# A change to a kernel

A Trainium2 kernel in Tile. Each change is traced through the code before it is run; then its result is given, and at the end why.

## The inputs

From the reference program:

~~~python
D_MODEL = 1024
BATCH = 1
SEQ = 1024
DEPTH = 1
GRID_W = 64
CTX_LEN = 256
LRU_WIDTH = 1024
LRU_HEADS = 8
LRU_HEAD_DIM = LRU_WIDTH // LRU_HEADS
LRU_C = 8.0
CONV_WIDTH = 4
CONV_PAD_LEFT = 2
CONV_PAD_RIGHT = CONV_WIDTH - 1 - CONV_PAD_LEFT
FOURIER_WIDTH = 512
FOURIER_GROUPS = 4
FOURIER_GROUP_DIM = FOURIER_WIDTH // FOURIER_GROUPS
N_BRANCHES = 2
IN_COLS = 2 * LRU_WIDTH + FOURIER_WIDTH + N_BRANCHES * D_MODEL
D_FF = 4 * D_MODEL
N_MOD = 6
EPS = 1e-6
POS_MAX_PERIOD = 10000.0
kernel_name = "hybrid_rglru_fnet_dit_block"
_drawn_inputs = setup_inputs
def setup_inputs(seed: int = 0) -> dict:
    key = jax.random.key(seed)
    ks = jax.random.split(key, 24)
    f32 = jnp.float32
    nrm = lambda k, shape, fan_in: jax.random.normal(k, shape, f32) * (fan_in ** -0.5)
    u = jax.random.uniform(ks[12], (DEPTH, 2, LRU_WIDTH), f32, minval=0.9, maxval=0.999)
    s = u ** (1.0 / LRU_C)
    lam = jnp.log(s) - jnp.log1p(-s)
    return {
        "x": jax.random.normal(ks[0], (BATCH, SEQ, D_MODEL), f32),
        "c": jax.random.normal(ks[1], (BATCH, D_MODEL), f32),
        "ctx": jax.random.normal(ks[2], (BATCH, CTX_LEN, D_MODEL), f32),
        "c_ctx": jax.random.normal(ks[3], (D_MODEL,), f32),
        "w_mod": nrm(ks[4], (DEPTH, D_MODEL, N_MOD * D_MODEL), D_MODEL),
        "b_mod": 0.01 * jax.random.normal(ks[5], (DEPTH, N_MOD * D_MODEL), f32),
        "g_mix": 1.0 + 0.05 * jax.random.normal(ks[6], (DEPTH, D_MODEL), f32),
        "w_in": nrm(ks[7], (DEPTH, D_MODEL, IN_COLS), D_MODEL),
        "conv_w": nrm(ks[8], (DEPTH, CONV_WIDTH, LRU_WIDTH), CONV_WIDTH),
        "conv_b": 0.01 * jax.random.normal(ks[9], (DEPTH, LRU_WIDTH), f32),
        "w_a": nrm(ks[10], (DEPTH, 2, LRU_HEADS, LRU_HEAD_DIM, LRU_HEAD_DIM), LRU_HEAD_DIM),
        "b_a": 0.01 * jax.random.normal(ks[11], (DEPTH, 2, LRU_WIDTH), f32),
        "w_x": nrm(ks[13], (DEPTH, 2, LRU_HEADS, LRU_HEAD_DIM, LRU_HEAD_DIM), LRU_HEAD_DIM),
        "b_x": 0.01 * jax.random.normal(ks[14], (DEPTH, 2, LRU_WIDTH), f32),
        "lam": lam,
        "w_lru_out": nrm(ks[15], (DEPTH, LRU_WIDTH, D_MODEL), LRU_WIDTH),
        "w_f_out": nrm(ks[16], (DEPTH, FOURIER_WIDTH, D_MODEL), FOURIER_WIDTH),
        "w_out": nrm(ks[17], (DEPTH, D_MODEL, D_MODEL), D_MODEL),
        "g_mlp": 1.0 + 0.05 * jax.random.normal(ks[18], (DEPTH, D_MODEL), f32),
        "w1": nrm(ks[19], (DEPTH, D_MODEL, D_FF), D_MODEL),
        "w2": nrm(ks[20], (DEPTH, D_FF, D_MODEL), D_FF),
        "g_final": 1.0 + 0.05 * jax.random.normal(ks[21], (D_MODEL,), f32),
    }
def setup_inputs(seed=0):
    import zlib
    import numpy as np
    out = dict(_drawn_inputs(seed))
    spreads = {}
    factors = {'conv_b': 4.135, 'b_a': 55.934, 'b_x': 22.208}
    for name, (base, spread) in spreads.items():
        noise = np.random.default_rng([zlib.crc32(name.encode()), seed]).standard_normal(out[name].shape)
        drawn = base * np.exp(spread * noise) if base else spread * noise
        out[name] = __import__('jax').numpy.asarray(drawn.astype(out[name].dtype))
    for name, factor in factors.items():
        out[name] = (out[name] * factor).astype(out[name].dtype)
    return out
~~~

## The kernel

This version passes the check below.

~~~python
import math
from contextlib import ExitStack, contextmanager
import numpy as np
import concourse.bass as bass
import concourse.tile as tile
from concourse import mybir
from concourse._compat import with_exitstack
from concourse.masks import make_identity
F32 = mybir.dt.float32
F32R = mybir.dt.float32r
BF16 = mybir.dt.bfloat16
I32 = mybir.dt.int32
AF = mybir.ActivationFunctionType
ALU = mybir.AluOpType
P = 128
D = 1024
T = 1024
TC = 256
TL = T + TC
KT = 8
FF = 4096
HB = 512
NK = 258
PAGE = 1032
EPS = 1e-6
PRIO = 600
GC0 = math.sqrt(2.0 / math.pi)
GC1 = GC0 * 0.044715
V_C, V_CC, V_GMIX, V_GMLP, V_CW, V_CB, V_BA, V_BX, V_LAM = 0, 8, 16, 24, 32, 64, 72, 88, 104
V_SH1, V_SC1, V_SH2, V_SC2 = 120, 128, 136, 144
NV = 152
WIN_UY, WIN_UF, WIN_GA, WIN_GB = 8, 16, 20, 28
def f32(ap):
    return ap.bitcast(F32)
@with_exitstack
def block_kernel(es: ExitStack, tc: tile.TileContext, a, out):
    nc = tc.nc
    V, S, PE = nc.vector, nc.scalar, nc.tensor
    dma = nc.sync.dma_start
    const = es.enter_context(tc.tile_pool(name="const", bufs=1))
    wp = es.enter_context(tc.tile_pool(name="wp", bufs=3))
    sm = es.enter_context(tc.tile_pool(name="sm", bufs=4))
    pg = es.enter_context(tc.tile_pool(name="pg", bufs=24))
    psum = es.enter_context(tc.tile_pool(name="psum", bufs=3, space=bass.MemoryType.PSUM))
    dram = es.enter_context(tc.tile_pool(name="dram", bufs=1, space=bass.MemoryType.DRAM))
    uid = [0]
    def nm(s):
        uid[0] += 1
        return f"{s}_{uid[0]}"
    def page(shape, dt=F32, pool=None, tag="s"):
        return (pool or pg).tile(shape, dt, tag=tag, name=nm("pg"))
    def mm_ps():
        return psum.tile([P, 1024], F32, tag="mm", name=nm("mm"))
    def sm_ps():
        return psum.tile([P, HB], F32, tag="sm", name=nm("smp"), bufs=2)
    def wr_tile():
        return wp.tile([P, 1024], F32, tag="wr", name=nm("wr"))
    def tiny(w, dt=F32):
        return sm.tile([P, 32], dt, tag="tiny", name=nm("tiny"), bufs=12)[:, 0:w]
    def split(src, hi, lo):
        return S.activation(hi, src, AF.Copy), V.tensor_tensor(lo, src, f32(hi), ALU.subtract)
    @contextmanager
    def after(*ops):
        with ExitStack() as st:
            for o in ops:
                st.enter_context(tc.issue_after(o.ins))
            yield
    class Stream:
        def __init__(self, items):
            self.items, self.raw, self.done, self.i = items, [], [], 0
        def take(self, prio=PRIO):
            if prio is not None:
                with tc.high_priority(offset=prio):
                    self.ahead()
            w = self.done[self.i]
            self.done[self.i] = None
            self.i += 1
            return w
        def ahead(self, split_to=None, load_to=None):
            while len(self.raw) < min(self.i + 4 if load_to is None else load_to, len(self.items)):
                src, shape = self.items[len(self.raw)]
                r = wr_tile()[:, 0:shape[1] * shape[2]]
                dma(r, src)
                self.raw.append(r)
            while len(self.done) < min(self.i + 3 if split_to is None else split_to, len(self.items)):
                j = len(self.done)
                r, shape = self.raw[j], self.items[j][1]
                h, l = (wp.tile([P, 1024], F32R, tag=t, name=nm(t), bufs=n)[:, 0:shape[1] * shape[2]]
                        for t, n in (("wh", 3), ("wl", 3)))
                if shape[1] == 5:
                    V.tensor_tensor(r[:, 256:512], r[:, 0:256], r[:, 256:512], ALU.add)
                    V.scalar_tensor_tensor(r[:, 0:256], r[:, 0:256], 2.0, r[:, 256:512], ALU.mult, ALU.subtract)
                split(r, h, l)
                self.done.append([t.rearrange("p (a b) -> p a b", b=shape[2]) for t in (h, l)])
    W8 = (P, KT, P)
    order = [(a["win"][WIN_UF + g], W8) for g in range(4)]
    order += [(a["win"][WIN_GA + m], W8) for m in range(KT - 1)]
    order += [(a["win"][0], W8), (a["win"][WIN_GA + KT - 1], W8)]
    for h in range(KT):
        order.append((a["wg"][h], (P, 4, P)))
        if h + 1 < KT:
            order.append((a["win"][h + 1], W8))
        order += [(a["win"][WIN_UY + h], W8), (a["wf"][h], (P, 5, P)), (a["win"][WIN_GB + h], W8)]
    order += [(a["wlo"][m], W8) for m in range(KT)]
    order += [(a["w1"][f], W8) for f in range(FF // P)]
    weights = Stream(order)
    def passes(w, x):
        return ((w[0], x[0]), (w[0], x[1]), (w[1], x[0]))
    ident = const.tile([P, P], F32, name="ident")
    make_identity(nc, ident)
    ones = const.tile([P, P], F32, name="ones")
    V.memset(ones, 1.0)
    eps = const.tile([P, 1], F32, name="eps")
    V.memset(eps, EPS)
    pv = const.tile([P, NV], F32, name="pv")
    half = const.tile([P, 48], F32, name="half")
    def col(i, t=pv):
        return t[:, i:i + 1]
    def prep_vectors():
        for r0, n in ((0, 120), (120, 32)):
            raw = wp.tile([P, 1024], F32, tag="wr", name=nm("wr"))[:, 0:P]
            dma(raw[0:n], a["vecs"][r0:r0 + n])
            ps = sm_ps()
            PE.transpose(ps[:, 0:n], raw[0:n], ident[0:n, 0:n])
            V.tensor_copy(pv[:, r0:r0 + n], ps[:, 0:n])
        t = tiny(16)
        S.activation(t, pv[:, 0:16], AF.Tanh, scale=0.5)
        V.scalar_tensor_tensor(t, t, 1.0, pv[:, 0:16], ALU.add, ALU.mult)
        V.tensor_scalar(silu, t, 0.5, None, ALU.mult)
        V.tensor_scalar(half[:, 0:32], pv[:, V_BA:V_BA + 32], 0.5, None, ALU.mult)
        t2 = tiny(16)
        V.tensor_scalar(t2[:, 0:8], pv[:, V_SC1:V_SC1 + 8], 1.0, None, ALU.add)
        V.tensor_tensor(gb[:, 0:8], t2[:, 0:8], pv[:, V_GMIX:V_GMIX + 8], ALU.mult)
        V.tensor_scalar(t2[:, 8:16], pv[:, V_SC2:V_SC2 + 8], 1.0, None, ALU.add)
        V.tensor_tensor(gb[:, 8:16], t2[:, 8:16], pv[:, V_GMLP:V_GMLP + 8], ALU.mult)
    silu = const.tile([P, 16], F32, name="silu")
    gb = const.tile([P, 16], F32, name="gb")
    lneg = const.tile([P, 16], F32, name="lneg")
    lhalf = const.tile([P, 16], F32, name="lhalf")
    def prep_lam():
        lam = pv[:, V_LAM:V_LAM + 16]
        ab, z, d, s2, acc = tiny(16), tiny(16), tiny(16), tiny(16), tiny(16)
        V.scalar_tensor_tensor(ab, lam, -1.0, lam, ALU.mult, ALU.max)
        S.activation(z, ab, AF.Exp, scale=-1.0)
        V.tensor_scalar(d, z, 2.0, None, ALU.add)
        V.reciprocal(d, d)
        V.tensor_tensor(z, z, d, ALU.mult)
        V.tensor_tensor(s2, z, z, ALU.mult)
        V.tensor_scalar(acc, s2, 1.0 / 17, 1.0 / 15, ALU.mult, ALU.add)
        for k in (13, 11, 9, 7, 5, 3, 1):
            V.tensor_tensor(acc, acc, s2, ALU.mult)
            V.tensor_scalar(acc, acc, 1.0 / k, None, ALU.add)
        V.tensor_tensor(acc, acc, z, ALU.mult)
        V.tensor_scalar(d, lam, -1.0, 0.0, ALU.mult, ALU.max)
        V.scalar_tensor_tensor(acc, acc, 2.0, d, ALU.mult, ALU.add)
        V.tensor_scalar(lneg, acc, -4.0, None, ALU.mult)
        V.tensor_scalar(lhalf, acc, -2.0, None, ALU.mult)
    def rstd(ss):
        r = tiny(ss.shape[1])
        S.activation(r, ss, AF.Sqrt, scale=1.0 / D, bias=eps)
        V.reciprocal(r, r)
        return r
    def square_sum(src, dst):
        j = sm.tile([P, 1024], BF16, tag="jk", name=nm("jk"), bufs=2)
        S.activation(j[:, 0:src.shape[1]], src, AF.Square, accum_out=dst)
    ga_d = dram.tile([KT, P, T], F32, name="ga_d")
    z_d = dram.tile([KT, P, T], F32, name="z_d")
    gt_d = dram.tile([2, D], F32, name="gt_d")
    gyb_d = dram.tile([KT, P, T], F32, name="gyb_d")
    mod = const.tile([P, 64], F32, name="mod")
    M_SH1, M_GS1, M_SHC, M_GSC, M_SH2, M_GS2 = 0, 8, 16, 24, 32, 40
    def gemv_load(kp, new):
        wm = [new([P, 2, 4 * P]) for _ in range(4)]
        for i in range(4):
            dma(wm[i], a["wm0"][kp, :, 2 * i:2 * i + 2, :])
        return wm
    def gemv_acc(wm, which, acc=None, ks=range(KT)):
        if acc is None:
            acc = sm.tile([P, 4 * P], F32, tag="acc", name=nm("acc"), bufs=2)
        for k in ks:
            sc = col(8 * which + k, silu)
            w = wm[k // 2][:, k % 2, :]
            if k == 0:
                V.tensor_scalar(acc, w, sc, None, ALU.mult)
            else:
                V.scalar_tensor_tensor(acc, w, sc, acc, ALU.mult, ALU.add)
        return acc
    def gemv_cols(kp, which, acc, ps=None):
        ps = sm_ps() if ps is None else ps
        for j in range(4):
            PE.matmul(ps[:, j:j + 1], acc[:, P * j:P * (j + 1)], ones[:, 0:1], start=True, stop=True)
        b, kt = (M_SH1, M_SHC)[which] + 2 * kp, 2 * kp
        d = mod[:, b + 8:b + 10]
        V.tensor_tensor(mod[:, b:b + 2], ps[:, 0:4:2], pv[:, V_SH1 + kt:V_SH1 + kt + 2], ALU.add)
        V.tensor_tensor(d, ps[:, 1:4:2], pv[:, V_GMIX + kt:V_GMIX + kt + 2], ALU.mult)
        V.tensor_tensor(d, d, gb[:, kt:kt + 2], ALU.add)
    class Gemvs:
        def __init__(self):
            self.order, self.k, self.acc = [1, 2, 0, 3], 0, None
        def steps(self, n, last=None):
            if self.k == KT:
                self.reduce()
            with after(*([last] if last else [])):
                for k in range(self.k, self.k + n):
                    if k == 0:
                        self.acc = wr_tile()
                    w = wr_tile()
                    dma(w, a["wm1"][k, :, self.order[0] * D:(self.order[0] + 1) * D])
                    if k == 0:
                        V.tensor_scalar(self.acc, w, col(k, silu), None, ALU.mult)
                    else:
                        V.scalar_tensor_tensor(self.acc, w, col(k, silu), self.acc, ALU.mult, ALU.add)
                    self.k = k + 1
        def reduce(self):
            c0 = self.order.pop(0)
            self.k = 0
            if c0 in (0, 3):
                self.rows(c0 // 3)
            else:
                self.cols(c0)
        def rows(self, i):
            br = wr_tile()
            dma(br, a["brow"][i].partition_broadcast(P))
            for h in range(2):
                s = slice(h * HB, (h + 1) * HB)
                ps = sm_ps()
                PE.matmul(ps, ones, self.acc[:, s], start=True, stop=True)
                V.tensor_tensor(br[:, s], br[:, s], ps, ALU.add)
            dma(gt_d[i:i + 1], br[0:1])
        def cols(self, c0):
            ps = sm_ps()
            for k in range(KT):
                PE.matmul(ps[:, k:k + 1], self.acc[:, k * P:(k + 1) * P], ones[:, 0:1], start=True, stop=True)
            if c0 == 1:
                V.tensor_tensor(mod[:, M_SH2:M_SH2 + 8], ps[:, 0:8], pv[:, V_SH2:V_SH2 + 8], ALU.add)
            else:
                d = mod[:, M_GS2:M_GS2 + 8]
                V.tensor_tensor(d, ps[:, 0:8], pv[:, V_GMLP:V_GMLP + 8], ALU.mult)
                V.tensor_tensor(d, d, gb[:, 8:16], ALU.add)
    gv = Gemvs()
    hT = [[page([P, T], F32R) for _ in range(2)] for _ in range(KT)]
    hC, ab = [], []
    a64 = const.tile([P, 2, 2, NK], F32R, tag="gt", name="a64")
    def lat_mm(ps, w, k):
        for i, (l, r) in enumerate(passes(w, hT[k])):
            for h in range(2):
                PE.matmul(ps[:, h * HB:(h + 1) * HB], l[:, k, :], r[:, h * HB:(h + 1) * HB],
                          start=k == 0 and i == 0, stop=k == KT - 1 and i == 2)
    def mm_lat(prio=PRIO):
        w = weights.take(prio)
        ps = mm_ps()
        for k in range(KT):
            lat_mm(ps, w, k)
        return ps
    with tc.tile_pool(name="xp", bufs=17, reuse_waits="tile") as xp:
        def xpage(shape, dt=F32):
            return page(shape, dt, xp, "x")
        er, ersel, ec2 = xpage([16, HB]), xpage([16, T]), xpage([P, HB])
        prep_vectors()
        for t, n in ((er, "er"), (ersel, "sel"), (ec2, "ec2")):
            dma(t, a[n])
        ers, selr = xpage([16, 2, HB], F32R), xpage([16, T], F32R)
        V.tensor_copy(selr, ersel)
        split(er, ers[:, 0], ers[:, 1])
        xs, ss, pos = [], tiny(8), []
        for i in range(KT):
            xs.append(xpage([P, D]))
            dma(xs[i], a["x"][i * P:(i + 1) * P])
        wm = [gemv_load(0, page)]
        weights.ahead(0, 3)
        wm.append(gemv_load(1, page))
        for i in range(KT):
            if i < 6:
                if i % 2 == 0:
                    ps = mm_ps()
                pos.append(ps[:, (i % 2) * HB:(i % 2 + 1) * HB])
            else:
                pos.append(sm_ps())
            for j in range(2):
                PE.matmul(pos[i], selr[:, i * P:(i + 1) * P], ers[:, j], start=j == 0, stop=j == 1)
        rs = []
        def add_pos(i):
            V.tensor_tensor(xs[i][:, 0:HB], xs[i][:, 0:HB], pos[i], ALU.add)
            V.tensor_tensor(xs[i][:, HB:D], xs[i][:, HB:D], ec2, ALU.add)
            square_sum(xs[i], ss[:, i:i + 1])
            rs.append(tiny(1))
            S.activation(rs[i], ss[:, i:i + 1], AF.Sqrt, scale=1.0 / D, bias=eps)
        def normalise(i):
            V.reciprocal(rs[i], rs[i])
            if i % 2 == 0 or i == KT - 1:
                S.activation(xs[i], xs[i], AF.Copy, scale=rs[i])
            else:
                V.tensor_scalar(xs[i], xs[i], rs[i], None, ALU.mult)
        def transposed(kt):
            pss = [sm_ps() for _ in range(2)]
            for h in range(2):
                for i in range(4):
                    PE.transpose(pss[h][:, i * P:(i + 1) * P], xs[4 * h + i][:, kt * P:(kt + 1) * P], ident)
            return pss
        def modulate(kt, pss, between=None):
            hf = xpage([P, T])
            for h in range(2):
                s = slice(h * HB, (h + 1) * HB)
                S.activation(hf[:, s], pss[h], AF.Identity, scale=col(M_GS1 + kt, mod), bias=col(M_SH1 + kt, mod))
                if between:
                    split(hf[:, s], *(t[:, s] for t in hT[kt]))
                    between(h)
            if not between:
                split(hf, *hT[kt])
        with tc.manual_schedule(engines={mybir.EngineType.PE, mybir.EngineType.DVE, mybir.EngineType.Activation}):
            S.activation(tiny(1), eps, AF.Sqrt)
            for i in range(KT):
                add_pos(i)
                if i > 1:
                    normalise(i - 2)
            acc = gemv_acc(wm[0], 0, None, range(2))
            normalise(KT - 2)
            gemv_acc(wm[0], 0, acc, range(2, 5))
            normalise(KT - 1)
            gemv_acc(wm[0], 0, acc, range(5, 8))
            pt = transposed(0)
            weights.ahead(1, 3)
            weights.ahead(2, 3)
            gemv_cols(0, 0, acc, mm_ps())
            acc = gemv_acc(wm[1], 0, None, (0, 1))
            modulate(0, pt, lambda h: gemv_acc(wm[1], 0, acc, (2,)) if h == 0 else None)
            pt = transposed(1)
            weights.ahead(3, 3)
            gemv_acc(wm[1], 0, acc, range(3, 6))
            modulate(1, pt)
            gemv_acc(wm[1], 0, acc, range(6, 8))
            wuf = list(weights.done)
            psf = [mm_ps() for _ in range(3)]
            def uf_mm(kt, gs=range(3)):
                for g in gs:
                    lat_mm(psf[g], wuf[g], kt)
            uf_mm(0)
            uf_mm(1, (0, 1))
            for kt in range(2, KT):
                if kt % 2 == 0:
                    gemv_cols(kt // 2, 0, acc)
                    if kt < 6:
                        wm.append(gemv_load(kt // 2 + 1, page))
                        acc = gemv_acc(wm[kt // 2 + 1], 0, None, range(4))
                pt = transposed(kt)
                if kt == 2:
                    uf_mm(1, (2,))
                modulate(kt, pt)
                if kt % 2 == 0 and kt < 6:
                    gemv_acc(wm[kt // 2 + 1], 0, acc, range(4, 8))
                if kt == KT - 1:
                    for _ in range(3):
                        weights.take(0)
                if kt > 2:
                    uf_mm(kt - 1)
            uf_mm(KT - 1)
        def merge_gate(m, new=xpage):
            ps = mm_lat()
            g = new([P, T])
            S.activation(g, ps, AF.Tanh, scale=0.5)
            dma(ga_d[m], g)
        dcs = sm.tile([P, 130], F32, tag="dcs", name="dcs", bufs=1)
        dma(dcs, a["dcs"])
        dch = sm.tile([P, 130], F32R, tag="dch", name="dch", bufs=1)
        dcl = sm.tile([P, 130], F32R, tag="dcl", name="dcl", bufs=1)
        split(dcs, dch, dcl)
        tab = []
        def load_tab(i):
            r = page([P, 2, 2, NK], F32, xp, "x")
            dma(r, a["tab"][i])
            h, l = page([P, 2, 2, NK], F32R, xp, "x"), page([P, 2, 2, NK], F32R, xp, "x")
            split(r, h, l)
            tab.append((h, l, r))
        e256 = sm.tile([P, 2, 2], F32, tag="e256", name="e256", bufs=1)
        pq = [[page([P, 4, 256], F32R, xp, "x") for _ in range(2)] for _ in range(2)]
        p64 = sm.tile([P, 4, 4], F32, tag="p64", name="p64", bufs=1)
        def fourier_in(psu):
            u = xpage([P, T])
            S.activation(u, psu, AF.Copy)
            return u
        def fold(g, u):
            e, o, f = (page([P, T], F32, xp, "x") for _ in range(3))
            V.tensor_tensor(e[:, 1:512], u[:, 1:512], u[:, 1023:512:-1], ALU.add)
            V.tensor_copy(e[:, 0:1], u[:, 0:1])
            V.tensor_copy(e[:, 512:513], u[:, 512:513])
            V.tensor_tensor(o[:, 1:512], u[:, 1:512], u[:, 1023:512:-1], ALU.subtract)
            V.tensor_tensor(f[:, 0:256], e[:, 0:256], e[:, 512:256:-1], ALU.add)
            V.tensor_tensor(f[:, 256:512], e[:, 0:256], e[:, 512:256:-1], ALU.subtract)
            V.memset(f[:, 512:513], 0.0)
            V.tensor_tensor(f[:, 513:768], o[:, 1:256], o[:, 511:256:-1], ALU.subtract)
            V.tensor_tensor(f[:, 768:1023], o[:, 1:256], o[:, 511:256:-1], ALU.add)
            V.tensor_copy(f[:, 1023:1024], o[:, 256:257])
            V.tensor_copy(e256[:, g // 2, g % 2:g % 2 + 1], e[:, 256:257])
            fh, fl = page([P, T], F32R, xp, "x"), page([P, T], F32R, xp, "x")
            split(f, fh, fl)
            return fh, fl
        def channels(g, fh, fl):
            ps = mm_ps()
            for q in range(8):
                n0, n1 = (0, 66) if q < 4 else (66, 130)
                o0 = 66 * q if q < 4 else HB + 64 * (q - 4)
                for i, (l, r) in enumerate(passes((fh, fl), (dch, dcl))):
                    PE.matmul(ps[:, o0:o0 + n1 - n0], l[:, q * P:(q + 1) * P], r[:, n0:n1],
                              start=i == 0, stop=i == 2)
            for s, (o0, n) in enumerate(((0, 66), (HB, 64))):
                src = ps[:, o0:o0 + 4 * n].rearrange("p (q j) -> p q j", j=n)
                hi, lo = (t[:, :, 64 * g:64 * g + 64] for t in pq[s])
                S.activation(hi, src[:, :, 0:64], AF.Copy)
                V.tensor_tensor(lo, src[:, :, 0:64], f32(hi), ALU.subtract)
                if s == 0:
                    V.tensor_copy(p64[:, :, g:g + 1], src[:, :, 64:65])
        def load_ctx():
            sc_ = tiny(2)
            for i in range(2):
                xt = xpage([P, D])
                dma(xt, a["ctx"][i * P:(i + 1) * P])
                square_sum(xt, sc_[:, i:i + 1])
                xcn.append(xt)
            r = rstd(sc_)
            for i in range(2):
                S.activation(xcn[i], xcn[i], AF.Copy, scale=r[:, i:i + 1])
        def ctx_in(kt):
            ps = sm_ps()
            for i in range(2):
                PE.transpose(ps[:, i * P:(i + 1) * P], xcn[i][:, kt * P:(kt + 1) * P], ident)
            hf = sm.tile([P, TC], F32, tag="jk", name=nm("hfc"), bufs=2)
            S.activation(hf, ps[:, 0:TC], AF.Identity, scale=col(M_GSC + kt, mod), bias=col(M_SHC + kt, mod))
            split(hf, hC[kt // 4][0][:, kt % 4, :], hC[kt // 4][1][:, kt % 4, :])
        xcn = []
        us = [fourier_in(p) for p in psf]
        us.append(fourier_in(mm_lat()))
        load_ctx()
        hC += [[page([P, 4, TC], F32R) for _ in range(2)] for _ in range(2)]
        for g in range(4):
            f = fold(g, us[g])
            merge_gate(g)
            channels(g, *f)
        for i in range(2):
            load_tab(i)
        alt = xpage([P, NK])
        dma(alt, a["alt"].partition_broadcast(P))
        for kt in range(0, KT, 2):
            gemv_cols(kt // 2, 1, gemv_acc(gemv_load(kt // 2, page), 1))
            for k in (kt, kt + 1):
                ctx_in(k)
            if kt < 6:
                merge_gate(4 + kt // 2)
        ab += [page([P, 2, 2, NK], F32R) for _ in range(4)]
        pse = sm_ps()
        for g2 in range(2):
            PE.matmul(pse[64 * g2:64 * g2 + 64, 0:2], dcs[:, 0:64], e256[:, :, g2], start=True, stop=True)
        PE.matmul(pse[0:4, 2:3], e256.rearrange("p a b -> p (a b)"), dcs[:, 64:65], start=True, stop=True)
        es256 = sm.tile([P, 3], F32, tag="es256", name="es256", bufs=1)
        V.tensor_copy(es256[:, 0:2], pse[:, 0:2])
        V.tensor_copy(es256[0:4, 2:3], pse[0:4, 2:3])
        ps = mm_ps()
        for par in range(2):
            for q in range(2):
                PE.matmul(ps[0:4, par * HB:par * HB + NK], p64[:, 2 * par + q, :], tab[0][2][:, par, q, :],
                          start=q == 0, stop=q == 1)
        af = xpage([P, 2, NK])
        V.memset(af, 0.0)
        V.scalar_tensor_tensor(af[0:4, 0, :], alt[0:4], es256[0:4, 2:3], ps[0:4, 0:NK], ALU.mult, ALU.add)
        V.tensor_copy(af[0:4, 1, :], ps[0:4, HB:HB + NK])
        split(af, a64[:, 0], a64[:, 1])
        for s in range(2):
            for ct in range(2):
                ps = mm_ps()
                for par in range(2):
                    n = 0
                    for q in range(2):
                        w = [t[:, 2 * par + q, ct * P:(ct + 1) * P] for t in pq[s]]
                        x = [t[:, par, q, :] for t in tab[s][0:2]]
                        for l, r in passes(w, x):
                            PE.matmul(ps[:, par * HB:par * HB + NK], l, r, start=n == 0, stop=n == 5)
                            n += 1
                af = page([P, 2, NK], F32, xp, "x")
                if s == 0:
                    V.scalar_tensor_tensor(af[:, 0, :], alt, es256[:, ct:ct + 1], ps[:, 0:NK], ALU.mult, ALU.add)
                else:
                    S.activation(af[:, 0, :], ps[:, 0:NK], AF.Copy)
                S.activation(af[:, 1, :], ps[:, HB:HB + NK], AF.Copy)
                t = ab[2 * s + ct]
                split(af, t[:, 0], t[:, 1])
    prep_lam()
    with tc.tile_pool(name="lp", bufs=14, reuse_waits="tile") as lp:
        def lt(dt=F32, n=TL):
            return lp.tile([P, TL], dt, tag="l", name=nm("l"))[:, 0:n]
        def conv(hd):
            w = weights.take()
            ps, pc = mm_ps(), sm_ps()
            for k in range(KT):
                lat_mm(ps, w, k)
                for i, (l, r) in enumerate(passes(w, hC[k // 4])):
                    PE.matmul(pc[:, 0:TC], l[:, k, :], r[:, k % 4, :],
                              start=k == 0 and i == 0, stop=k == KT - 1 and i == 2)
            with tc.high_priority(offset=150):
                return conv_out(hd, ps, pc)
        def conv_out(hd, ps, pc):
            xc = lt()
            for src, o0, n in ((ps, 0, T), (pc, T, TC)):
                dst = xc[:, o0:o0 + n]
                S.activation(dst, src[:, 0:n], AF.Identity, scale=col(V_CW + 16 + hd), bias=col(V_CB + hd))
                for k, d0, d1, s0 in ((0, 2, n, 0), (1, 1, n, 0), (3, 0, n - 1, 1)):
                    V.scalar_tensor_tensor(dst[:, d0:d1], src[:, s0:s0 + d1 - d0], col(V_CW + 8 * k + hd),
                                           dst[:, d0:d1], ALU.mult, ALU.add)
            xh, xl = lt(F32R), lt(F32R)
            split(xc, xh, xl)
            return xc, xh, xl
        def gates(hd, xc, xh, xl):
            w = weights.take()
            tt = []
            for j in range(4):
                wj = [t[:, j, :] for t in w]
                ps, pc = mm_ps(), sm_ps()
                for i, (l, r) in enumerate(passes(wj, (xh, xl))):
                    for h in range(2):
                        PE.matmul(ps[:, h * HB:(h + 1) * HB], l, r[:, h * HB:(h + 1) * HB], start=i == 0, stop=i == 2)
                    PE.matmul(pc[:, 0:TC], l, r[:, T:TL], start=i == 0, stop=i == 2)
                d, kind = j // 2, j % 2
                t = lt()
                b = col(16 * kind + 8 * d + hd, half)
                S.activation(t[:, 0:T], ps, AF.Tanh, scale=0.5, bias=b)
                S.activation(t[:, T:TL], pc[:, 0:TC], AF.Tanh, scale=0.5, bias=b)
                tt.append(t)
            hs, st = [], []
            for d in range(2):
                tr, ti = tt[2 * d], tt[2 * d + 1]
                q = lt()
                i = 8 * d + hd
                S.activation(q, tr, AF.Tanh, scale=col(i, lhalf), bias=col(i, lhalf))
                S.activation(tr, tr, AF.Exp, scale=col(i, lneg), bias=col(i, lneg))
                V.scalar_tensor_tensor(q, tr, 1.0, q, ALU.add, ALU.mult)
                S.activation(tr, q, AF.Copy, bias=1.0)
                V.scalar_tensor_tensor(q, q, 2.0, q, ALU.add, ALU.mult)
                V.scalar_tensor_tensor(ti, ti, 1.0, xc, ALU.add, ALU.mult)
                st.append((tr, ti, q))
            for d in range(2):
                q = st[d][2]
                S.activation(q, q, AF.Sqrt, scale=-0.25)
            for d in range(2):
                tr, ti, q = st[d]
                V.tensor_tensor(ti, ti, q, ALU.mult)
                if d == 0:
                    V.tensor_tensor_scan(q[:, T:TL], tr[:, T:TL], ti[:, T:TL], 0.0, ALU.mult, ALU.add)
                    V.tensor_tensor_scan(q[:, 0:T], tr[:, 0:T], ti[:, 0:T], q[:, TL - 1:TL], ALU.mult, ALU.add)
                else:
                    rv = lambda t, lo, hi: t[:, lo:hi][:, ::-1]
                    V.tensor_tensor_scan(rv(q, T, TL), rv(tr, T, TL), rv(ti, T, TL), 0.0, ALU.mult, ALU.add)
                    V.tensor_tensor_scan(rv(q, 0, T), rv(tr, 0, T), rv(ti, 0, T), q[:, T:T + 1], ALU.mult, ALU.add)
                hs.append(q)
            y = hs[0][:, 0:T]
            return y, V.tensor_tensor(y, y, hs[1][:, 0:T], ALU.add)
        def gelu_out(hd, y):
            ps = mm_lat(PRIO if hd + 1 < KT else None)
            t = lt(n=T)
            S.activation(t, ps, AF.Square, scale=math.sqrt(GC1))
            V.scalar_tensor_tensor(t, t, GC0, ps, ALU.add, ALU.mult)
            S.activation(t, t, AF.Tanh)
            V.scalar_tensor_tensor(t, t, 1.0, ps, ALU.add, ALU.mult)
            V.scalar_tensor_tensor(t, t, 0.5, y, ALU.mult, ALU.mult)
            if hd + 1 < KT:
                dma(z_d[hd], t)
            return t
        def fourier_out(m):
            prio = PRIO if m + 1 < KT else None
            if prio is None:
                with tc.high_priority(offset=PRIO):
                    weights.ahead(weights.i + 2)
            w5 = weights.take(prio)
            uv = []
            for s in range(2):
                ps = mm_ps()
                for par in range(2):
                    o = ps[:, par * HB:par * HB + NK]
                    n = 0
                    for ct in range(2):
                        t = ab[2 * s + ct]
                        w = [x[:, 2 * (1 - s) + ct, :] for x in w5]
                        for l, r in passes(w, (t[:, 0, par, :], t[:, 1, par, :])):
                            PE.matmul(o, l, r, start=n == 0, stop=s == 1 and n == 5)
                            n += 1
                    if s == 0:
                        w = [x[:, 4, :] for x in w5]
                        for i, (l, r) in enumerate(passes(w, (a64[:, 0, par, :], a64[:, 1, par, :]))):
                            PE.matmul(o, l, r, start=False, stop=i == 2)
                uv.append(ps)
            U, W = uv
            yb = lt(n=T)
            lo, hi = (slice(0, 513, 2), slice(1, 512, 2)), (slice(1022, 513, -2), slice(1023, 512, -2))
            ulo, uhi = (slice(0, 257), slice(HB, HB + 256)), (slice(1, 256), slice(HB, HB + 256))
            for p in range(2):
              with tc.high_priority(offset=150):
                S.activation(yb[:, lo[p]], U[:, ulo[p]], AF.Copy)
                S.activation(yb[:, hi[p]], U[:, uhi[p]], AF.Copy)
            for p in range(2):
              with tc.high_priority(offset=150):
                V.tensor_tensor(yb[:, lo[p]], yb[:, lo[p]], W[:, ulo[p]], ALU.subtract)
                V.tensor_tensor(yb[:, hi[p]], yb[:, hi[p]], W[:, uhi[p]], ALU.add)
            ps = mm_lat(prio)
            if prio is None:
                weights.ahead()
            g = lt(n=T)
            S.activation(g, ps, AF.Tanh, scale=0.5)
            V.scalar_tensor_tensor(yb, g, 1.0, yb, ALU.add, ALU.mult)
            dma(gyb_d[m], yb)
        def load_z(k):
            hi, lo = page([P, T], F32R), page([P, T], F32R)
            r = wr_tile()
            dma(r, z_d[k])
            split(r, hi, lo)
            return hi, lo
        z = []
        cur = conv(0)
        merge_gate(KT - 1, lambda shape: lt(n=T))
        for hd in range(KT):
            y, last = gates(hd, *cur)
            if hd + 1 < KT:
                cur = conv(hd + 1)
            else:
                z += [load_z(k) for k in range(2)]
            t = gelu_out(hd, y)
            gv.steps(4, last)
            fourier_out(hd)
        z += [load_z(k) for k in range(2, 4)]
        hi, lo = page([P, T], F32R), page([P, T], F32R)
        split(t, hi, lo)
        zlast = (hi, lo)
    with tc.tile_pool(name="yp", bufs=17, reuse_waits="tile") as yp:
        def ypage(shape, dt=F32):
            return page(shape, dt, yp, "y")
        z += [load_z(k) for k in range(4, KT - 1)]
        z.append(zlast)
        gv.steps(0)
        gt = const.tile([P, D], F32, tag="gt", name="gt1")
        dma(gt, gt_d[0].partition_broadcast(P))
        def load_split(src, hi, lo, gate=None):
            r = wr_tile()[:, 0:src.shape[1]]
            dma(r, src)
            if gate is not None:
                V.tensor_tensor(r, r, gate, ALU.mult)
            split(r, hi, lo)
        def load_wo(dh, k):
            s = slice(dh * HB, (dh + 1) * HB)
            t = (page if dh else ypage)([P, 2, HB], F32R)
            load_split(a["w_out"][k * P:(k + 1) * P, s], t[:, 0], t[:, 1])
            return t
        merged, wo = [], [[], []]
        def merge_mm(ps, w, k0, k1):
            for k in range(k0, k1):
                for i, (l, r) in enumerate(passes(w, z[k])):
                    for h in range(2):
                        PE.matmul(ps[:, h * HB:(h + 1) * HB], l[:, k, :], r[:, h * HB:(h + 1) * HB],
                                  start=k == 0 and i == 0, stop=k == KT - 1 and i == 2)
        def merge_out(m, ps):
            gm, gy = (wp.tile([P, T], F32, tag="wr", name=nm("wr")) for _ in range(2))
            dma(gm, ga_d[m])
            dma(gy, gyb_d[m])
            V.scalar_tensor_tensor(gm, gm, 1.0, ps, ALU.add, ALU.mult)
            V.tensor_tensor(gy, gy, gm, ALU.add)
            pool = page if m < 4 else ypage
            hi, lo = pool([P, T], F32R), pool([P, T], F32R)
            S.activation(hi, gy, AF.Copy, scale=0.5)
            V.scalar_tensor_tensor(lo, gy, 0.5, f32(hi), ALU.mult, ALU.subtract)
            merged.append((hi, lo))
        pss, ws = [mm_ps() for _ in range(2)], [weights.take() for _ in range(2)]
        for k0, k1 in ((0, 4), (4, 8)):
            for ps, w in zip(pss, ws):
                merge_mm(ps, w, k0, k1)
        for m in range(KT):
            if m >= 2:
                pss.append(mm_ps())
                merge_mm(pss[m], weights.take(), 0, KT)
            merge_out(m, pss[m])
            if m >= 4:
                wo[0] += [load_wo(0, 2 * (m - 4) + k) for k in range(2)]
        x2 = [page([P, D]) for _ in range(KT)]
        h2 = [[None] * KT for _ in range(2)]
        ss2 = tiny(8)
        xn = [None] * KT
        def norm_tile(i):
            square_sum(x2[i], ss2[:, i:i + 1])
            r = rstd(ss2[:, i:i + 1])
            xn[i] = ypage([P, D])
            V.tensor_scalar(xn[i], x2[i], r, None, ALU.mult)
        def norm_half(h):
            for kt in range(KT):
                ps = sm_ps()
                for i in range(4):
                    PE.transpose(ps[:, i * P:(i + 1) * P], xn[4 * h + i][:, kt * P:(kt + 1) * P], ident)
                hf = sm.tile([P, HB], F32, tag="jk", name=nm("hf"), bufs=2)
                if kt % 2:
                    V.tensor_scalar(hf, ps, col(M_GS2 + kt, mod), col(M_SH2 + kt, mod), ALU.mult, ALU.add)
                else:
                    S.activation(hf, ps, AF.Identity, scale=col(M_GS2 + kt, mod), bias=col(M_SH2 + kt, mod))
                t = (page if h else ypage)([P, 2, HB], F32R)
                split(hf, t[:, 0], t[:, 1])
                h2[h][kt] = t
        def out_mm(ps, dh, i, k0, k1):
            for k in range(k0, k1):
                m = [t[:, i * P:(i + 1) * P] for t in merged[k]]
                for j, (l, r) in enumerate(passes(m, (wo[dh][k][:, 0], wo[dh][k][:, 1]))):
                    PE.matmul(ps, l, r, start=k == 0 and j == 0, stop=k == KT - 1 and j == 2)
        for i in range(KT):
            dma(x2[i], a["x"][i * P:(i + 1) * P])
        for dh in range(2):
            s = slice(dh * HB, (dh + 1) * HB)
            pss = []
            def out_ps():
                t = mm_ps()
                pss.extend([t[:, 0:HB], t[:, HB:2 * HB]])
            if dh == 0:
                out_ps()
                for k0, k1 in ((0, 7), (7, 8)):
                    for i in range(2):
                        out_mm(pss[i], dh, i, k0, k1)
            for i in range(KT):
                if i >= len(pss):
                    out_ps()
                if dh or i >= 2:
                    out_mm(pss[i], dh, i, 0, KT)
                g = sm.tile([P, HB], F32, tag="jk", name=nm("g"), bufs=2)
                if dh == 0:
                    pos = page([P, D])
                    dma(pos, a["pos"][i * P:(i + 1) * P])
                    V.tensor_tensor(x2[i], x2[i], pos, ALU.add)
                    if i >= 2:
                        wo[1].append(load_wo(1, i - 2))
                    if i == KT - 1:
                        wo[1] += [load_wo(1, k) for k in (6, 7)]
                with tc.high_priority(offset=150 if dh else 0):
                    V.tensor_tensor(g, pss[i], gt[:, s], ALU.mult)
                    V.tensor_tensor(x2[i][:, s], x2[i][:, s], g, ALU.add)
                if dh == 1:
                    norm_tile(i)
                    if i == 3:
                        norm_half(0)
        norm_half(1)
        gt2 = const.tile([P, D], F32, tag="gt", name="gt2")
        dma(gt2, gt_d[1].partition_broadcast(P))
        def ff1(ps, w, h):
            for k in range(KT):
                for i, (l, r) in enumerate(passes(w, (h2[h][k][:, 0], h2[h][k][:, 1]))):
                    PE.matmul(ps[:, h * HB:(h + 1) * HB], l[:, k, :], r,
                              start=k == 0 and i == 0, stop=k == KT - 1 and i == 2)
        def act(ps):
            r = ypage([P, T])
            S.activation(r, ps, AF.Relu)
            hi, lo = ypage([P, T], F32R), ypage([P, T], F32R)
            S.activation(hi, r, AF.Square)
            V.tensor_tensor(r, r, r, ALU.mult)
            V.tensor_tensor(lo, r, f32(hi), ALU.subtract)
            return hi, lo
        def load_w2(f):
            hi, lo = page([P, D], F32R), page([P, D], F32R)
            load_split(a["w2"][f * P:(f + 1) * P], hi, lo, gt2)
            return hi, lo
        def ff2(ps, i, f0, f1, hs=(0, 1)):
            for f in range(f0, f1):
                l2 = [t[:, i * P:(i + 1) * P] for t in av[f]]
                for j, (l, r) in enumerate(passes(l2, wv[f])):
                    for h in hs:
                        PE.matmul(ps[:, h * HB:(h + 1) * HB], l, r[:, h * HB:(h + 1) * HB],
                                  start=f == 0 and j == 0, stop=f == CH - 1 and j == 2)
        def finish(i):
            square_sum(x2[i], ssf[:, i:i + 1])
            r = rstd(ssf[:, i:i + 1])
            V.scalar_tensor_tensor(x2[i], x2[i], r, gfin, ALU.mult, ALU.mult)
            dma(out[i * P:(i + 1) * P], x2[i])
        CH = 4
        NC = FF // P // CH
        ssf = tiny(8)
        for c in range(NC):
            av, wv = [], []
            if c == 0:
                ws, pss = [weights.take() for _ in range(3)], [mm_ps() for _ in range(3)]
                for h in range(2):
                    for w, ps in zip(ws, pss):
                        ff1(ps, w, h)
                for j, ps in enumerate(pss):
                    av.append(act(ps))
                    wv.append(load_w2(j))
            for f in range(len(av), CH):
                w, ps = weights.take(), mm_ps()
                for h in range(2):
                    ff1(ps, w, h)
                av.append(act(ps))
                wv.append(load_w2(c * CH + f))
            pss = [mm_ps() for _ in range(2)]
            for f0, f1 in ((0, CH - 1), (CH - 1, CH)):
                for i in range(2):
                    ff2(pss[i], i, f0, f1)
            if c == NC - 1:
                gfin = wp.tile([P, D], F32, tag="wr", name="gfin")
                dma(gfin, a["g_final"].partition_broadcast(P))
            for i in range(KT):
                if i >= 2:
                    pss.append(mm_ps())
                    for hs in ((0,), (1,)) if c == NC - 1 and i == KT - 1 else ((0, 1),):
                        ff2(pss[i], i, 0, CH, hs)
                if c < NC - 1 or i < KT - 1:
                    V.tensor_tensor(x2[i], x2[i], pss[i], ALU.add)
                if c == NC - 1 and i:
                    finish(i - 1)
        i = KT - 1
        hs = (slice(0, HB), slice(HB, D))
        xg = wp.tile([P, 1024], F32, tag="wr", name=nm("wr"))
        st = tiny(2)
        for h, s in enumerate(hs):
            V.tensor_tensor(x2[i][:, s], x2[i][:, s], pss[i][:, s], ALU.add)
            square_sum(x2[i][:, s], st[:, h:h + 1])
            V.tensor_tensor(xg[:, s], x2[i][:, s], gfin[:, s], ALU.mult)
        V.tensor_tensor(ssf[:, i:i + 1], st[:, 0:1], st[:, 1:2], ALU.add)
        r = rstd(ssf[:, i:i + 1])
        V.tensor_scalar(xg[:, hs[0]], xg[:, hs[0]], r, None, ALU.mult)
        S.activation(xg[:, hs[1]], xg[:, hs[1]], AF.Copy, scale=r)
        for s in hs:
            dma(out[i * P:(i + 1) * P, s], xg[:, s])
def _sincos(pos, dim):
    half = dim // 2
    freqs = np.exp(np.float32(-math.log(10000.0)) * np.arange(half, dtype=np.float32) / np.float32(half))
    ang = pos.astype(np.float32)[:, None] * freqs[None, :].astype(np.float32)
    return np.concatenate([np.sin(ang), np.cos(ang)], axis=-1).astype(np.float32)
def _tables():
    c = {}
    c["er"] = _sincos(np.arange(16), 512)
    ec = _sincos(np.arange(64), 512)
    c["pos"] = np.concatenate([np.repeat(c["er"], 64, 0), np.tile(ec, (16, 1))], 1)
    c["ec2"] = np.concatenate([ec, ec], 0)
    sel = np.zeros((16, T), np.float32)
    sel[np.arange(T) // 64, np.arange(T)] = 1.0
    c["sel"] = sel
    ch = np.arange(128)[:, None]
    dcs = np.zeros((128, 130))
    dcs[:, 0:65] = np.cos(2 * np.pi * ((ch * np.arange(65)[None]) % 128) / 128)
    dcs[:, 66:130] = np.sin(2 * np.pi * ((ch * np.arange(64)[None]) % 128) / 128)
    c["dcs"] = dcs.astype(np.float32)
    norm = 1.0 / math.sqrt(T * 128)
    t0 = np.arange(256)[:, None]
    ke, ko = np.arange(257)[None], np.arange(256)[None]
    tab = np.zeros((4, 256, NK))
    tab[0, :, 0:257] = np.cos(2 * np.pi * ((t0 * ke) % 512) / 512)
    tab[1, :, 0:256] = np.cos(2 * np.pi * ((t0 * (2 * ko + 1)) % 1024) / 1024)
    tab[2, :, 0:257] = np.sin(2 * np.pi * ((t0 * ke) % 512) / 512)
    tab[3, :, 0:256] = np.sin(2 * np.pi * (((t0 + 1) * (2 * ko + 1)) % 1024) / 1024)
    tab = (tab * norm).astype(np.float32).reshape(2, 2, 2, 128, NK)
    c["tab"] = np.ascontiguousarray(tab.transpose(0, 3, 1, 2, 4))
    alt = np.zeros(NK)
    alt[0:257] = norm * (1 - 2 * (np.arange(257) % 2))
    c["alt"] = alt.astype(np.float32)
    return c
def _pages(w):
    k, n = w.shape
    return w.reshape(k // P, P, n // P, P).transpose(2, 1, 0, 3)
def _arrays(i):
    r = {k: np.asarray(v) for k, v in i.items()}
    d = {"x": r["x"][0], "ctx": r["ctx"][0], "w_out": r["w_out"][0], "w2": r["w2"][0], "g_final": r["g_final"]}
    bm = r["b_mod"][0].reshape(6, KT, P)
    rows = lambda v: np.asarray(v).reshape(-1, P)
    d["vecs"] = np.concatenate([
        rows(r["c"]), rows(r["c_ctx"]), rows(r["g_mix"]), rows(r["g_mlp"]), rows(r["conv_w"]), rows(r["conv_b"]),
        rows(r["b_a"]), rows(r["b_x"]), rows(r["lam"]), bm[0], bm[1], bm[3], bm[4]], 0)
    d["win"] = _pages(r["w_in"][0])
    d["wlo"] = _pages(r["w_lru_out"][0])
    d["w1"] = _pages(r["w1"][0])
    wa, wx = r["w_a"][0], r["w_x"][0]
    d["wg"] = np.stack([wa[0], wx[0], wa[1], wx[1]], 0).transpose(1, 2, 0, 3)
    wm = r["w_mod"][0]
    w0 = wm[:, 0:2 * D].reshape(KT, P, 2, KT // 2, 2, P)
    d["wm0"] = w0.transpose(3, 1, 0, 4, 2, 5).reshape(KT // 2, P, KT, 4 * P)
    d["wm1"] = wm[:, 2 * D:].reshape(KT, P, 4 * D)
    d["brow"] = np.stack([bm[2].reshape(D), bm[5].reshape(D)], 0)
    wf = r["w_f_out"][0].reshape(4, P, D)
    wl = wf[:, 0:64]
    wr = np.concatenate([np.zeros_like(wf[:, 0:1]), wf[:, :64:-1]], 1)
    m = np.zeros((KT, P, 5, P), wf.dtype)
    for s, w in enumerate((wl, wr)):
        w = w.reshape(2, P, KT, P)
        m[:, :, 2 * s:2 * s + 2, :] = w.transpose(2, 1, 0, 3)
    m[:, 0:4, 4, :] = wf[:, 64].reshape(4, KT, P).transpose(1, 0, 2)
    d["wf"] = m
    d.update(_tables())
    return {k: np.ascontiguousarray(v) for k, v in d.items()}
def kernel(**inputs):
    import concourse.bacc as bacc
    from concourse.bass_utils import run_bass_kernel_spmd
    nc = bacc.Bacc("TRN2", target_bir_lowering=False, num_devices=1, dynamic_dma_scratch_size=2048)
    arrays = _arrays(inputs)
    feed, aps = {}, {}
    for n, v in arrays.items():
        feed[f"in_{n}"] = v
        aps[n] = nc.dram_tensor(f"in_{n}", v.shape, mybir.dt.from_np(v.dtype), kind="ExternalInput").ap()
    out = nc.dram_tensor("out", (T, D), F32, kind="ExternalOutput").ap()
    with tile.TileContext(nc) as tc:
        block_kernel(tc, aps, out)
    res = run_bass_kernel_spmd(nc, [feed], core_ids=[0])
    return np.asarray(res.results[0]["out"]).reshape(1, T, D)
~~~

## The check

Each version is built for the chip and then run in the instruction-level simulator with its race detector on. The run must end, and the outputs must be finite and agree with the reference within bounds. A version can fail by a data race, a semaphore race, a deadlock, NaN or inf, wrong values, a read of memory that it has not written, or a refusal by the build. The simulator fills memory that was never written with NaN and refuses most reads of bytes that still belong to an earlier tile. Tile gives a tile its slot at its first write; tiles of one tag take their slots in the order in which the code first writes them, while other ready work may be reordered; a deadlock over slots is found when the kernel is built. The race detector takes semaphore waits and drains, with what follows from them, as order. Queue order serves between TensorE's matmuls and transposes, except in the row-tile case below; on another engine it does not order a compute instruction's write after an earlier compute instruction's read, whatever the distance. It also counts as data races, when nothing orders them, two engines on one PSUM bank and 32-partition quadrant, reads included; two matmuls from different row tiles of one tiling mode into one bank and quadrant; and two Pool instructions in which different Q7 cores both read or both write the same 16 partitions, the cores being counted from each operand's start partition. A wait on an engine's compute instruction covers its earlier compute instructions. Most reads of SBUF or PSUM bytes last written under another tensor's name are refused, padding included.

## Change 1, to the kernel above

~~~diff
--- before.py
+++ after.py
@@ -38,7 +38,7 @@
     V, S, PE = nc.vector, nc.scalar, nc.tensor
     dma = nc.sync.dma_start
     const = es.enter_context(tc.tile_pool(name="const", bufs=1))
-    wp = es.enter_context(tc.tile_pool(name="wp", bufs=3))
+    wp = es.enter_context(tc.tile_pool(name="wp", bufs=4))
     sm = es.enter_context(tc.tile_pool(name="sm", bufs=4))
     pg = es.enter_context(tc.tile_pool(name="pg", bufs=24))
     psum = es.enter_context(tc.tile_pool(name="psum", bufs=3, space=bass.MemoryType.PSUM))
@@ -169,6 +169,7 @@
     gyb_d = dram.tile([KT, P, T], F32, name="gyb_d")
     mod = const.tile([P, 64], F32, name="mod")
     M_SH1, M_GS1, M_SHC, M_GSC, M_SH2, M_GS2 = 0, 8, 16, 24, 32, 40
+    gacc, nacc = const.tile([P, D], F32, name="gacc"), [0]
     def gemv_load(kp, new):
         wm = [new([P, 2, 4 * P]) for _ in range(4)]
         for i in range(4):
@@ -176,7 +177,8 @@
         return wm
     def gemv_acc(wm, which, acc=None, ks=range(KT)):
         if acc is None:
-            acc = sm.tile([P, 4 * P], F32, tag="acc", name=nm("acc"), bufs=2)
+            acc = gacc[:, 4 * P * (nacc[0] % 2):4 * P * (nacc[0] % 2 + 1)]
+            nacc[0] += 1
         for k in ks:
             sc = col(8 * which + k, silu)
             w = wm[k // 2][:, k % 2, :]
@@ -196,14 +198,12 @@
         V.tensor_tensor(d, d, gb[:, kt:kt + 2], ALU.add)
     class Gemvs:
         def __init__(self):
-            self.order, self.k, self.acc = [1, 2, 0, 3], 0, None
+            self.order, self.k, self.acc = [1, 2, 0, 3], 0, gacc
         def steps(self, n, last=None):
             if self.k == KT:
                 self.reduce()
             with after(*([last] if last else [])):
                 for k in range(self.k, self.k + n):
-                    if k == 0:
-                        self.acc = wr_tile()
                     w = wr_tile()
                     dma(w, a["wm1"][k, :, self.order[0] * D:(self.order[0] + 1) * D])
                     if k == 0:
@@ -252,7 +252,7 @@
         for k in range(KT):
             lat_mm(ps, w, k)
         return ps
-    with tc.tile_pool(name="xp", bufs=17, reuse_waits="tile") as xp:
+    with tc.tile_pool(name="xp", bufs=16, reuse_waits="tile") as xp:
         def xpage(shape, dt=F32):
             return page(shape, dt, xp, "x")
         er, ersel, ec2 = xpage([16, HB]), xpage([16, T]), xpage([P, HB])
@@ -485,7 +485,7 @@
     prep_lam()
     with tc.tile_pool(name="lp", bufs=14, reuse_waits="tile") as lp:
         def lt(dt=F32, n=TL):
-            return lp.tile([P, TL], dt, tag="l", name=nm("l"))[:, 0:n]
+            return lp.tile([P, n], dt, tag="l" if n == TL else "t", name=nm("l"), bufs=11 if n == TL else 3)
         def conv(hd):
             w = weights.take()
             ps, pc = mm_ps(), sm_ps()
@@ -626,7 +626,7 @@
         hi, lo = page([P, T], F32R), page([P, T], F32R)
         split(t, hi, lo)
         zlast = (hi, lo)
-    with tc.tile_pool(name="yp", bufs=17, reuse_waits="tile") as yp:
+    with tc.tile_pool(name="yp", bufs=16, reuse_waits="tile") as yp:
         def ypage(shape, dt=F32):
             return page(shape, dt, yp, "y")
         z += [load_z(k) for k in range(4, KT - 1)]
~~~

### Trace

1. The diff, hunk by hunk.
 - `wp` goes from bufs 3 to 4. Tag `wr` takes the pool default, so it has 4 slots; `wh` and `wl` keep their explicit 3.
 - `gacc`, [P, 1024] F32 in `const`, is new, with counter `nacc`.
 - `gemv_acc` takes alternate 512-column halves of `gacc` in place of tag `acc` (2 slots).
 - `Gemvs.acc` becomes `gacc` and no longer a `wr` tile.
 - `xp` goes from 17 slots to 16.
 - `lt` is split: tag `l` (11 slots of [P, 1280]) and tag `t` (3 slots of [P, 1024]).
 - `yp` goes from 17 slots to 16.

2. Space, in bytes per partition, with small tiles rounded up to 32.
 - `const` before: 512 + 512 + 32 + 608 + 192 + 4*64 + 256 + 4128 = 6496. It gains 4096 for `gacc`.
 - `sm` before: tiny 1536, acc 4096, jk 4096, three 544s, 32 + 64 + 32, in total 11488. It loses 4096, which cancels `gacc`.
 - `wp`: 9 * 4096 = 36864 becomes 40960. `pg`: 24 * 4128 = 99072.
 - The base goes from 153920 to 158016. The largest scoped pool is `lp`: 14 * 5120 = 71680 becomes 11 * 5120 + 3 * 4096 = 68608.
 - The peak goes from 225600 to 226624. The Trainium skill on SBUF gives 224 KiB = 229376 active less the descriptor scratch. The kernel sets that to 2048, which leaves about 227,170. The peak fits by about 540.

3. `gacc` as the accumulator of `gemv_acc`. Is a half overwritten before its reader has finished? The `k == 0` operation writes the whole half, `V.tensor_scalar(acc, w, sc, None, ALU.mult)`, so no unwritten byte is read. `gemv_cols` reads it on TensorE. There are 4 latent and 4 context accumulations, alternating halves 0, 1, 0, 1. The third is written over the first after `gemv_cols(0, ...)` in code order. Tile tracks the write after read on the tile and adds the wait.

4. `gacc` in `Gemvs`. `steps(4)` runs once per head: k = 0..3, then k = 4..7, then on the following call `reduce()` reads `self.acc` before the next `k == 0` write. The matmuls of `rows` or `cols` read it and the next `V.tensor_scalar(self.acc, ...)` follows in code order, so the tracked dependency orders them. The last context `gemv_cols` also precedes the first `steps`. The name stays `gacc` throughout, so the read is not of another tensor's bytes.

5. Tag `wr`, 4 slots. The stream keeps at most one unsplit raw in steady state and three in the preload. `merge_out` adds `gm` and `gy`, which makes three; `xg` with `gfin` is two. The long-lived accumulator has left the tag. No tag pressure arises here.

6. Tags `l` and `t`. Can they run out? In `gates`, xc, xh, xl, four `tt` and two `q` make at most 9 live; `conv(hd + 1)` then adds 3 beside `y`. The need is at most 9 of 11. For `t` at hd = 7: gelu `t` lives until the final `split(t, hi, lo)`, with `yb` and `g` beside it, so 3 of 3. A full tile in place of a slice is passed to `split`, whose `bitcast` is already applied to whole tiles in `fold`. This is exact but sufficient.

7. `xp`, 16 slots.
 - Start: ec2, ers, selr and eight `xs` = 11.
 - `fold(1)` at its peak: two remaining `us`, two `xcn`, four `pq`, e, o, f, fh, fl = 13.
 - After `load_tab(1)`: four `pq`, two `xcn`, h0, l0, r0, h1, l1, `alt`, then one gate page = 13.
 So 16 covers it.

8. `yp`, the merge phase, 16 slots. From m = 4 each trip writes `hi, lo` and two `load_wo(0, ...)` tiles: 4 trips of 4 make 16 at m = 7. All 16 fit, and none is needed beyond that until dh = 1.

9. `yp`, dh = 1. At i = 3 the merged tiles of m >= 4 hold 8, xn[0..3] hold 4, and `norm_half(0)` wants 8 more with 4 free. Does it stick? `out_mm` for i = 4..7 needs only TensorE and `mm` slots. Pairs (4, 5) and (6, 7) use two `mm` tiles, and the slots of (0, 1) and (2, 3) are freed by operations already runnable. So those matmuls can run ahead and release the 8 merged tiles. The remaining h2 tiles and xn[4..7] then fit. At 17 slots the same stall occurred one tile later. This suspicion closes.

10. `yp`, the feed-forward phase, chunk c = 0. `norm_half(0)` used `t = (page if h else ypage)([P, 2, HB], F32R)` with h = 0, so 8 yp slots hold `h2[0]`. `ff1(ps, w, 0)` reads them for every f in all chunks, so they stay until the last chunk. `act` does:
 `r = ypage([P, T])`, then `hi, lo = ypage(...), ypage(...)`, then writes `hi`, squares `r` in place, and `V.tensor_tensor(lo, r, f32(hi), ALU.subtract)`.
 - f = 0: 8 + r + hi + lo = 11; r is released, 10 remain.
 - f = 1: peak 13, 12 remain. f = 2: peak 15, 14 remain.
 - f = 3: r takes slot 15, hi takes slot 16, and `lo` needs a 17th. `r` is an input of that very instruction, so it cannot be released first.

11. Can any of the 16 be freed otherwise?
 - `av[0..2]` are read by `ff2` for i = 0..7. The first pass `ff2(pss[i], i, 0, 3)` covers only i = 0, 1. From i = 2, each group runs f = 0..3. `mm` has 3 slots: groups 0, 1 and 2 hold them until their f = 3 matmuls, which need `av[3]`, the pair whose `lo` is blocked. Group 3 never gets a slot, so `av[0]` is never released.
 - `h2[0]` needs `ff1` of f = 4 onward. Its `mm_ps()` tiles come later in the same tag than the `ff2` tiles, so it waits behind them.
 - The `xn` tiles are already gone after `norm_half(1)`.
 `lo` waits on `av` or `h2[0]`, and both wait on `lo`. The need is exactly 8 + 8 + 1 = 17, which was the old count.

12. Weighing. Steps 3 to 9 close, and step 2 fits with a thin margin, the only other possible refusal. The cycle of steps 10 and 11 depends on no scheduling choice: no order of ready work supplies a 17th slot. The forecast is that the build's slot allocation stops at the write of the fourth `lo` in chunk 0, a deadlock over `yp`.

Verdict before the run: it deadlocks (chance of passing: 4 in 100).

### Result

The version deadlocked.

~~~text
DeadlockException: Deadlock detected!
Tile pg_927_6508 (needed by I-6513, InstActivation from kernel.py::61) is waiting for a slot of tag 's' of pool 'pg' (bufs=24); all of that tag's slots are held by pg_742_5222, pg_743_5223, pg_744_5224, pg_745_5225, pg_746_5226, pg_747_5227, pg_748_5228, pg_749_5229, pg_849_5886, pg_852_5896, pg_855_5906, pg_858_5916, pg_861_5926, pg_864_5936, pg_867_5946, pg_870_5956, pg_887_6134, pg_888_6135, pg_893_6148, pg_894_6149, pg_899_6162, pg_900_6163, pg_909_6231, pg_910_6232.
Tile wh_931_6517 (needed by I-6519, InstActivation from kernel.py::61) is waiting for a slot of tag 'wh' of pool 'wp' (bufs=3); all of that tag's slots are held by wh_879_5976, wh_903_6171, wh_921_6448.
Tile wr_940_6584 (needed by I-6585, InstDMACopy from kernel.py::83) is waiting for a slot of tag 'wr' of pool 'wp' (bufs=4); all of that tag's slots are held by wr_920_6446, wr_929_6510, wr_930_6515, wr_939_6579.
Tile pg_908_6227 (needed by I-6230, InstTensorTensor from kernel.py::752) is waiting for a slot of tag 'y' of pool 'yp' (bufs=16); all of that tag's slots are held by pg_807_5668, pg_810_5678, pg_813_5688, pg_816_5698, pg_819_5708, pg_822_5718, pg_825_5728, pg_828_5738, pg_885_6129, pg_886_6130, pg_891_6143, pg_892_6144, pg_897_6157, pg_898_6158, pg_906_6224, pg_907_6226.
Tile mm_915_6316 (needed by I-6317, InstMatmult from kernel.py::763) is waiting for a slot of tag 'mm' of pool 'psum' (bufs=3); all of that tag's slots are held by mm_912_6238, mm_913_6239, mm_914_6290.
If the tiles on a line above must be live at the same time, raise bufs= for their tag or give some of them another tag.
  line 894, in kernel: with tile.TileContext(nc) as tc:
~~~

## Trying a fix

Steps 10 and 11 found this: pg_908 is the fourth `lo`, and the 16 `y` holders are eight `h2[0]` tiles (pg_807 to pg_828), six `av` tiles (pg_885 to pg_898), then `r` pg_906 and `hi` pg_907. The `mm` line, with mm_915 waiting, is group 3.

~~~diff
--- before.py
+++ after.py
@@ -745,5 +745,5 @@
                               start=k == 0 and i == 0, stop=k == KT - 1 and i == 2)
         def act(ps):
-            r = ypage([P, T])
+            r = wr_tile()
             S.activation(r, ps, AF.Relu)
             hi, lo = ypage([P, T], F32R), ypage([P, T], F32R)
~~~

Without `r`, `yp` needs 8 + 8 = 16 slots. A 17th slot would reach 158016 + 69632 = 227648 bytes, about 480 over the limit. Tag `wr` must now hold at most three waiting raws after the triple take, beside `r`; later one raw, `r` and the `load_w2` tile suffice. `r` is written only once `ff1` is done, so it holds no slot early. Space is unchanged. A fault behind this one, or a race, is the remaining risk. Chance of passing: 90 in 100.

The patched version passed the check.

The run confirms that 16 `yp` slots suffice once `r` is out of that pool, and that four `wr` slots carry the load; the patched version was not run on a chip. The patch cures the fault for the check and keeps every line of the change. `r` now takes its slot in turn with the weight loads in `wr`. Working `act` in halves through a `jk` tile would be another place, untested.

## Why change 1 failed

A slot is freed only after its tile's last reader, so an output cannot take the slot of a tile that the same instruction still reads. The rule comes from how Tile hands out slots, and the message bears it out. Before the change, `bufs=17` met the peak exactly, with no slot to spare; that alone protected the fourth `act`.

On a chip. The build stops while the instructions are being ordered, so no program exists and nothing reaches a chip.

The trace in hindsight. Steps 10 and 11 decided it, and they hold: the count of live tiles at the fourth `act`, and the cycle that keeps any of them from being freed. Step 5 counted too few stream tiles: the three `weights.take()` calls in a row of chunk 0 can leave three unsplit raws in `wr`, not one, as the section on the fix counts. The message lists `wr` as full too, but its holders are weight tiles loaded for later work, stuck behind the cycle in `yp`; the patched version passed with the same four slots and `r` among them.

The result also bears out the outcome of steps 8 and 9: ordering got past the merge and `dh` = 1 phases, since `h2[0]` is complete among the holders. The message names no shortage in `xp` or in tags `l` and `t`, and the patched version's pass bears out that the layout of step 2 fits, because the patch left the sizes of all pools as they were; it does not measure the margin.

To carry over. When a change lowers a pool's `bufs`, count the live tiles of each tag that takes it at that tag's fullest line, including inputs of the instruction whose output needs the next slot. If the count exceeds `bufs`, ask whether a holder can be released without that output: in step 9 one can, and the order only waits; in step 11 none can, and it deadlocks. Where another buffer grew too, also check that the old count still fits in bytes.
